# A change to a kernel

A Trainium2 kernel in Tile. Each change is traced through the code before it is run; then its result is given, and at the end why.

## The inputs

From the reference program:

~~~python
D_MODEL = 1024
BATCH = 1
SEQ = 512
DEPTH = 2
N_A_LAYERS = DEPTH // 2
N_B_LAYERS = DEPTH - N_A_LAYERS
HEAD_DIM = 64
RWKV_HEADS = D_MODEL // HEAD_DIM
DECAY_LORA = 64
AAA_LORA = 64
GATE_LORA = 160
ATTN_HEADS = D_MODEL // HEAD_DIM
KV_HEADS = 4
GROUP = ATTN_HEADS // KV_HEADS
WINDOW = 128
BLOCK = 128
D_FF = 2816
CONV_WIDTH = 3
RMS_EPS = 1e-6
GN_EPS = 64e-5
NEG_INF = -1e30
CHUNK = 64
Q_BLOCK = 128
N_BUCKETS = 32
MAX_DISTANCE = 128
A_HEADS = 4
A_HEAD_DIM = 64
A_V_DIM = 2 * A_HEAD_DIM
A_WIDTH = A_HEADS * A_V_DIM
B_HEADS = 8
B_HEAD_DIM = 64
B_WIDTH = B_HEADS * B_HEAD_DIM
IDX_HEADS = 8
IDX_DIM = 64
TOPK_MAX = 256
BIAS_HEADS = A_HEADS + B_HEADS
L0_WIDTH = A_WIDTH + B_WIDTH
L0_SIZES = (A_HEADS * 2 * A_HEAD_DIM, A_HEADS * 2 * A_HEAD_DIM, A_WIDTH,
            B_WIDTH, B_HEAD_DIM, B_HEAD_DIM,
            IDX_HEADS * IDX_DIM, IDX_DIM, IDX_HEADS,
            L0_WIDTH)
L0_COLS = sum(L0_SIZES)
C_HEADS = 16
C_NOPE = 64
C_ROPE = 32
C_V = 64
def setup_inputs(seed=0):
    out = dict(first_inputs(seed))
    for name, value in second_inputs(seed + 1).items():
        if name != "x":
            out[name + "_2"] = value
    return out
def setup_inputs(seed=0):
    import zlib
    import numpy as np
    out = dict(_drawn_inputs(seed))
    spreads = {}
    factors = {'w_decay1': 8.0,
     'w_decay2': 8.0,
     'sinks': 8.0,
     'conv_b': 3.357,
     'rel_bias_2': 3.871,
     'e_norm_2': 8.0,
     'e_lam_q1_2': 8.0,
     'e_lam_k1_2': 8.0,
     'e_lam_q2_2': 8.0,
     'e_lam_k2_2': 8.0,
     'e_subln_2': 8.0,
     'o_norm_2': 8.0,
     'o_q_norm_2': 8.0,
     'o_kv_norm_2': 8.0,
     'final_norm_2': 2.829}
    for name, (base, spread) in spreads.items():
        noise = np.random.default_rng([zlib.crc32(name.encode()), seed]).standard_normal(out[name].shape)
        drawn = base * np.exp(spread * noise) if base else spread * noise
        out[name] = __import__('jax').numpy.asarray(drawn.astype(out[name].dtype))
    for name, factor in factors.items():
        out[name] = (out[name] * factor).astype(out[name].dtype)
    return out
~~~

## The kernel

This version passes the check below. Parts that the changes do not touch are left out, as marked.

~~~python
import math
from contextlib import ExitStack, contextmanager
import numpy as np
import concourse.bass as bass
import concourse.tile as tile
from concourse import mybir
F32 = mybir.dt.float32
F32R = mybir.dt.float32r
AF = mybir.ActivationFunctionType
ALU = mybir.AluOpType
AX = mybir.AxisListType
PSUM = bass.MemoryType.PSUM
D = 1024
T = 512
VE = (1, 2)
KT = 8
TT = 4
# ... lines 18 to 25 left out
VEC_COLS = {}
def _vec_layout():
    at = 0
# ... lines 29 to 35 left out
    ):
        VEC_COLS[name] = (at, n)
        at += n
    return at
# ... lines 40 to 42 left out
def _ff_perm():
    idx = []
    for i in range(NF):
        idx.append(np.arange(i * 128, (i + 1) * 128))
        idx.append(FF + np.arange(i * 128, (i + 1) * 128))
# ... lines 48 to 60 left out
def _swa_perm():
    idx = []
    for gp in range(2):
        for hg in range(4):
            for e in range(2):
                head = (2 * gp + e) * 4 + hg
                idx.append(np.arange(head * 64, head * 64 + 64))
# ... lines 68 to 84 left out
def constants():
# ... lines 86 to 98 left out
    sel = np.zeros((40, 4, 128), np.float32)
    for j in range(4):
        sel[2 * j, j, :64] = 1
        sel[2 * j + 1, j, 64:] = 1
    sel[32:] = sel[:8]
    c["c_sel"] = sel.reshape(40, 512)
# ... lines 105 to 123 left out
def layout(inp):
    g = {k: np.asarray(v) for k, v in inp.items()}
# ... lines 126 to 141 left out
    for n, (at, w) in VEC_COLS.items():
        allv[:, at : at + w] = _cols(vec[n])
# ... lines 144 to 149 left out
    a["w_v"] = _tm(g["w_rkv"][0, 2], 512)
# ... lines 151 to 169 left out
    at = np.cumsum([0, 512, 512, 512, 512, 64, 64, 512, 64, 8, 1024])
    p = [w[:, at[i] : at[i + 1]] for i in range(10)]
# ... lines 172 to 196 left out
    return {k: np.ascontiguousarray(v) for k, v in a.items()}
def run(gen):
    for _ in gen:
        pass
def woven(*gens):
    live = list(gens)
# ... lines 203 to 211 left out
def interleave(*gens):
    run(woven(*gens))
def even(*gens):
    for _, _, g in sorted(((k + 0.5) / n, i, g) for i, (g, n) in enumerate(gens) for k in range(n)):
        next(g, None)
    for g, _ in gens:
        run(g)
def take(gen, n):
    for _ in range(n):
        try:
            v = next(gen)
        except StopIteration:
            return
        yield v
def chain(*gens):
    for g in gens:
        yield from g
HALF = slice(0, 64), slice(64, 128)
class Net:
# ... lines 231 to 250 left out
    def nm(self, s):
        self.n += 1
        return f"{s}_{self.n}"
    def pool(self, name, bufs=1, space=None):
        kw = {"space": space} if space is not None else {}
        return self.tc.tile_pool(name=name, bufs=bufs, **kw)
    def ps(self):
        return self.pp.tile([128, 512], F32, tag="ps", name=self.nm("ps"))
# ... lines 259 to 261 left out
    def vec(self, name, j=0, w=1):
        at = VEC_COLS[name][0] + j
        return self.vecs[:, at : at + w]
# ... lines 265 to 285 left out
    def wload(self, src, cols):
        held = self.loaded.pop((src.tensor.name, src.offset, cols), None)
        if held:
            return held
        raw = self.wp.tile([128, 1024], F32, tag="wr", name=self.nm("wr"))
        wp = self.wx if self.wat == 2 else self.wp
        self.wat = (self.wat + 1) % self.wbufs
        hi = wp.tile([128, 1024], F32R, tag="wh", name=self.nm("wh"))
        lo = wp.tile([128, 1024], F32R, tag="wl", name=self.nm("wl"))
# ... lines 295 to 304 left out
        ps = self.ps()
# ... lines 306 to 310 left out
    def dense_fm(self, src, xs, tok=slice(0, T), then=None, hook=None, early=None, begun=None):
        n = len(xs)
        ps, hi, lo, k = begun or (self.ps(), None, None, 0)
        at = 0
        while at < n:
            w = min(8, n - at) if n != 22 else min(8 if at == 0 else 7, n - at)
            if begun is None:
                hi, lo = self.wload(src[:, at * 128 : (at + w) * 128], w * 128)
            for j in range(k, w):
                c = slice(j * 128, j * 128 + 128)
                self.mm3(ps[:, tok], hi[:, c], lo[:, c], xs[at + j][0][:, tok], xs[at + j][1][:, tok], at + j == 0, at + j == n - 1)
                if hook:
                    hook()
                if early is not None and at + j == n - 6:
                    self.ahead(early, early.shape[1])
            at += w
        if then is not None and (then.tensor.name, then.offset, min(1024, then.shape[1])) not in self.loaded:
# ... lines 328 to 330 left out
    def dense_tm(self, src, xs, width, evac, tts=range(TT), load=None):
        n = len(xs)
        pss = {tt: self.ps() for tt in tts}
        step = 1024 // width
        for at in range(0, n, step):
            w = min(step, n - at)
            hi, lo = (load or self.wload)(src[:, at * width : (at + w) * width], w * width)
            for tt in tts:
                t = slice(tt * 128, tt * 128 + 128)
                for j in range(w):
                    c = slice(j * width, (j + 1) * width)
                    self.mm3(pss[tt][:, :width], xs[at + j][0][:, t], xs[at + j][1][:, t], hi[:, c], lo[:, c],
                             at + j == 0, at + j == n - 1)
                if at + w == n:
                    evac(tt, pss[tt])
                yield
    def dense_first(self, name, n=6):
# ... lines 348 to 350 left out
        pss = [self.ps() for _ in range(n)]
# ... lines 352 to 355 left out
        def part(w, j, tok):
            for m in range(n):
                c = slice(m * 128, m * 128 + 128)
                for i, (a, b) in enumerate(((0, 0), (0, 1), (1, 0))):
                    self.nc.tensor.matmul(pss[m][:, tok], w[a][:, c], xs[j][b][:, tok], start=j == 0 and i == 0 and tok.start == 0, stop=j == KT - 1 and i == 2,
                                          skip_group_check=True)
        ws = []
        for j in range(split):
            ws.append(self.wload(src[j], n * 128))
# ... lines 365 to 379 left out
        self.first = pss, rr, self.rstd_row(rr)
# ... lines 381 to 395 left out
    def rstd_a(self, acc, n, tts=range(TT)):
        nc = self.nc
        p4 = self.ps()
        for tt in tts:
            nc.tensor.matmul(p4[:, tt : tt + 1], acc[:, tt * 128 : tt * 128 + 128], self.ones[:, 0:1], start=True, stop=True)
        return self.rstd_b(p4, n, tts)
    def rstd_b(self, p4, n, tts=range(TT)):
        nc = self.nc
        a, b = tts[0], tts[-1] + 1
        rs = self.sp.tile([128, TT], F32, tag="rs", name=self.nm("rs"), bufs=2)
        nc.vector.tensor_scalar(out=rs[:, a:b], in0=p4[:, a:b], scalar1=1.0 / n, scalar2=EPS, op0=ALU.mult, op1=ALU.add)
        rr = self.sp.tile([128, TT], F32, tag="rr", name=self.nm("rr"), bufs=4)
        nc.gpsimd.tensor_tensor(out=rr[:, a:b], in0=rs[:, a:b], in1=self.mhalf[:, a:b], op=ALU.pow)
        return rr
    def rstd_row(self, rr, tts=range(TT)):
        row = self.ps()
        for tt in tts:
            self.nc.tensor.matmul(row[:, tt * 128 : tt * 128 + 128], rr[:, tt : tt + 1].to_broadcast([128, 128]), self.ident, start=True, stop=True)
# ... lines 414 to 441 left out
    def project(self, src, xs, gain, yg, nxt, whole, name):
        nc = self.nc
        acc = self.sp.tile([128, T], F32, tag="ssacc", name=self.nm("acc"), bufs=2)
        H = [slice(0, T // 2), slice(T // 2, T)]
# ... lines 446 to 448 left out
        for i, (m, tok) in enumerate(jobs):
# ... lines 450 to 469 left out
    def finish(self, f, yg, acc):
        nc = self.nc
        tok = slice(f * T // 2, (f + 1) * T // 2)
        tts = range(2 * f, 2 * f + 2)
        rr = self.rstd_a(acc, D, tts)
        yield
        row = self.rstd_row(rr, tts)
# ... lines 477 to 499 left out
    def run(self, upto=99):
        nc = self.nc
        with self.pool("const") as cp, self.pool("res") as self.rp, self.pool("xn") as self.xp, self.pool("ss") as self.sp, \
                self.pool("psum", bufs=8, space=PSUM) as self.pp, self.pool("dram", space=bass.MemoryType.DRAM) as self.dp, ExitStack() as es:
            self.cp = cp
            self.ident = cp.tile([128, 128], F32, name="ident")
            self.vecs = cp.tile([128, NVEC], F32, name="vecs")
            self.ones = cp.tile([128, 1], F32, name="ones")
            nc.vector.memset(self.ones, 1.0)
            self.mhalf = cp.tile([128, 64], F32, name="mhalf")
            nc.vector.memset(self.mhalf, -0.5)
            self.wp = es.enter_context(self.pool("w", bufs=2))
            self.wbufs, self.wat = 2, 0
            self.rwkv()
            self.wx = es.enter_context(self.pool("wx"))
            self.wbufs = 3
            self.dump("x1", self.x)
            if upto <= 1:
                return self.finish_x()
            self.ffn(0, "ng10")
            self.dump("x2", self.x)
            if upto <= 2:
                return self.finish_x()
            self.swa()
            self.dump("x3", self.x)
            if upto <= 3:
                return self.finish_x()
            self.ffn(1, "e_norm")
            self.dump("x4", self.x)
            if upto <= 4:
                return self.finish_x()
            self.diffdsa()
            self.dump("x5", self.x)
            if upto <= 5:
                return self.finish_x()
            self.mla()
    def finish_x(self):
        self.nc.sync.dma_start(out=self.out, in_=self.x)
    def rwkv(self):
        nc = self.nc
        with ExitStack() as es:
# ... lines 541 to 546 left out
            hv = kp.tile([128, 32], F32, name="hv")
            t12 = [kp.tile([128, T], F32R, tag=f"t12{i}", name=f"t12{i}") for i in range(3)]
            sel = self.sp.tile([40, 4, 128], F32R, tag="ssacc", name="sel", bufs=2)
            krT = [self.sp.tile([40, T], F32R, tag=tag, name=f"krT{hf}", bufs=bufs) for hf, (tag, bufs) in enumerate((("ssacc", 2), ("rowsb", 1)))]
            blk2 = kp.tile([128, 2], F32, name="blk2")
            nc.sync.dma_start(out=blk2, in_=self.i["c_blk2"])
            rblk = kp.tile([128, 8, 16], F32, name="rblk")
            nc.gpsimd.memset(rblk, 0.0)
            t3 = [kp.tile([128, T], F32R, name=f"t3{m}") for m in range(3)]
            rk = [kp.tile([128, 4, 2, 2, 256], F32, tag=f"rk{hf}", name=f"rk{hf}") for hf in range(2)]
            KB = [t[:].rearrange("p j a b c -> p j (a b c)").rearrange("p j (c x) -> p j c x", x=128) for t in rk]
# ... lines 558 to 560 left out
            with self.pool("rw_mix") as mp:
# ... lines 562 to 566 left out
                nc.vector.tensor_scalar(out=hv[:, :8], in0=self.vec("wd0", 0, 8), scalar1=0.5, scalar2=None, op0=ALU.mult)
                nc.vector.tensor_scalar(out=hv[:, 8:], in0=self.vec("wd0", 8, 24), scalar1=-0.5, scalar2=None, op0=ALU.mult)
                row = self.rstd_row(rr)
                for m in range(8):
                    nc.gpsimd.tensor_tensor(out=rblk[:, m, 2 * m : 2 * m + 2], in0=blk2, in1=self.vec("r_k", m).to_broadcast([128, 2]), op=ALU.mult)
# ... lines 572 to 581 left out
                pss = [self.ps() for _ in range(6)]
                for j in range(KT):
# ... lines 584 to 586 left out
                    R.append(mix(0, j))
                    hi, lo = self.wload(self.i["w_rg"][j], 768)
                    for m in range(6):
                        c = slice(m * 128, m * 128 + 128)
                        self.mm3(pss[m], hi[:, c], lo[:, c], R[j][0], R[j][1], j == 0, j == KT - 1)
                def keep_raw(n, m, ps):
                    nc.scalar.activation(rk[m // 4][:, m % 4, :, "rk".index(n)], ps[:].rearrange("p (a b) -> p a b", a=2), AF.Copy)
                Wd = []
                for m in range(KT):
                    keep_raw("r", m, pss[m] if m < 6 else self.dense_fm(self.i["w_r"][m - 6], R))
                    mix(2, m, A[m])
                    if m >= 3:
                        Wd.append(mix(1, m - 3))
                Wd += [mix(1, j) for j in range(5, KT)]
                ps = self.dense_fm(self.i["w_l1"][0], Wd)
                tmp = mp.tile([128, T], F32, tag="mt", name="t1", bufs=3)
                nc.scalar.activation(tmp, ps, AF.Tanh)
                nc.scalar.activation(t12[0], tmp, AF.Copy)
                nc.vector.tensor_tensor(out=t12[2][:64], in0=tmp[:64], in1=t12[0][:64].bitcast(F32), op=ALU.subtract)
                norms = self.rwkv_norms(mp, rk, sel, blk2, krT)
                Wa, Wg = [], []
                for m in range(KT):
                    keep_raw("k", m, self.dense_fm(self.i["w_k"][m], A))
                    Wa.append(mix(4, m))
                    if m >= 3:
                        Wg.append(mix(5, m - 3))
                    next(norms)
                ps = self.dense_fm(self.i["w_l1"][1], Wa)
                next(norms)
                Wg += [mix(5, j) for j in range(5, KT)]
                nc.scalar.activation(t12[1], ps, AF.Copy)
                nc.vector.tensor_tensor(out=t12[2][64:], in0=ps[64:], in1=t12[1][64:].bitcast(F32), op=ALU.subtract)
                for m in range(2):
                    ps = self.dense_fm(self.i["w_g1"][m], Wg)
                    if m == 0:
                        XV = self.xp.tile([128, KT, T], F32, tag="xh", name="XV")
                    for j in range(4 * m, 4 * m + 4):
                        mix(3, j, XV[:, j])
                    n = (128, 64)[m]
                    sg = mp.tile([128, T], F32, tag="mt", name="sg", bufs=3)
                    nc.scalar.activation(sg[:n], ps[:n], AF.Tanh, scale=0.5)
                    nc.vector.tensor_scalar(out=sg[:n], in0=sg[:n], scalar1=0.5, scalar2=0.5, op0=ALU.mult, op1=ALU.add)
                    if m == 0:
                        self.split(t3[0][:], t3[1][:], sg)
                    else:
                        nc.scalar.activation(t3[2][:64], sg[:64], AF.Copy)
                        nc.vector.tensor_tensor(out=t3[2][32:64], in0=sg[32:64], in1=t3[2][32:64].bitcast(F32), op=ALU.subtract)
                run(norms)
            up = es.enter_context(self.pool("rw_uv"))
            UV = [up.tile([128, 8, 512], F32, tag=f"uv{hf}", name=f"UV{hf}") for hf in range(2)]
            PRt = [[up.tile([128, 4, 2, 128], F32, tag=f"pr{hf}{tt}", name=f"PR{hf}{tt}") for tt in range(2)] for hf in range(2)]
            PRx = self.rp.tile([128, 2, 8, 2, 128], F32, tag="x", name="PRx")
            PR = [[PRt[hf][c // 2][:, :, c % 2] if c < 4 else PRx[:, c // 2 - 2, 4 * hf : 4 * hf + 4, c % 2] for c in range(8)] for hf in range(2)]
            DC = [up.tile([128, 4, 8], F32, name=f"DC{hf}") for hf in range(2)]
# ... lines 641 to 660 stand in the diff
            ARx = self.xp.tile([128, 2, 2, 2, 8, 64], F32, tag="xh", name="ARx")
            AR = [[ARt[hf][c // 2][:, c % 2] if c < 4 else ARx[:, c // 2 - 2, hf, c % 2] for c in range(8)] for hf in range(2)]
# ... lines 663 to 669 stand in the diff
                nc.sync.dma_start(out=gnp[hf], in_=self.i["gn"][:, hf * 512 : hf * 512 + 512].partition_broadcast(128))
            ypl = [[((up, f"pr{hf}{f}"), (ap, f"ar{hf}{f}")) for f in range(2)] for hf in range(2)]
            Z = [lambda hf=hf: kp.tile([128, 512], F32, tag=f"t12{hf}", name=self.nm("Z")) for hf in range(2)]
            y = [[None, None], [None, None]]
            scan = self.rwkv_scan(ap, Z, AB, AR, KB, PR, DC, UV, bon, gnp, t3, w2, ypl, y)
            run(take(scan, 12))
            with self.after(self.mark.values()):
                run(sol[1])
            run(take(scan, 4))
            w2 += [self.wload(self.i["w_g2"][hf], 1024) for hf in range(2)]
            while not next(scan):
                pass
            yg = kp.tile([128, KT, T], F32, tag="rk0", name="yg")
            W = kp.tile([128, 2, 2, 1024], F32R, tag="rk1", name="W")
            acc = self.sp.tile([128, T], F32, tag="ssacc", name="acc", bufs=2)
            def out(f):
                tok = slice(f * 256, f * 256 + 256)
                def load(m):
                    if f:
                        return self.wload(self.i["w_or"][m], 1024)
                    raw = self.wp.tile([128, 1024], F32, tag="wr", name=self.nm("wr"))
                    nc.sync.dma_start(out=raw, in_=self.i["w_or"][m])
                    self.split(W[:, m % 2, 0], W[:, m % 2, 1], raw[:])
                    return W[:, m % 2, 0], W[:, m % 2, 1]
                nxt = load(0)
                for m in range(KT):
                    ps = self.ps()[:, :256]
                    hi, lo = nxt
                    if m < KT - 1:
                        nxt = load(m + 1)
                    if f and m < 4:
                        for j in (2 * m, 2 * m + 1):
                            nc.sync.dma_start(out=self.x[:, j], in_=self.i["x"][:, j])
                    if f and m == 4:
                        self.pre_start("ng02")
                    if f and m >= 4:
                        for _ in range(2):
                            next(fin[0], None)
                    for j in range(KT):
                        c = slice(j * 128, j * 128 + 128)
                        yh, yl = y[j // 4][f]
                        self.mm3(ps, hi[:, c], lo[:, c], yh[:, j % 4], yl[:, j % 4], j == 0, j == KT - 1)
                        if j % 4 == 3:
                            yield
                    nc.scalar.activation(yg[:, m, tok], ps, AF.Copy, scale=self.vec("ng01", m))
                    if m == 0:
                        nc.scalar.activation(acc[:, tok], ps, AF.Square)
# ... lines 717 to 721 left out
            interleave((scan, 1), (out(0), 1))
            self.x = self.rp.tile([128, KT, T], F32, tag="x", name="x")
            run(out(1))
# ... lines 725 to 728 left out
    def rwkv_norms(self, mp, rk, sel, blk2, krT):
# ... lines 730 to 732 left out
        nc.scalar.activation(sel, raw, AF.Copy)
# ... lines 734 to 738 left out
        def sums(m, sq):
            for tt in range(TT):
                o = (m // 4 * 4 + tt) * 8 + 2 * (m % 4)
                nc.tensor.matmul(pn[:, o : o + 2], sq[:, tt // 2, tt % 2 * 128 : tt % 2 * 128 + 128], blk2, start=True, stop=True)
# ... lines 743 to 749 left out
        for m in range(8):
            sq = self.sp.tile([128, 2, 256], F32, tag="sssq", name=self.nm("sq"), bufs=2)
            nc.scalar.activation(sq, rk[m // 4][:, m % 4, :, 1], AF.Square, scale=self.vec("k_k", m))
# ... lines 753 to 761 left out
        for hf in range(2):
            pt = self.ps()
            for tt in range(TT):
                nc.tensor.transpose(pt[:40, tt * 128 : tt * 128 + 128], kr[:, hf * 4 + tt], self.ident)
            nc.scalar.activation(krT[hf], pt[:40], AF.Copy)
            nc.vector.tensor_tensor(out=krT[hf][32:40], in0=pt[32:40], in1=krT[hf][32:40].bitcast(F32), op=ALU.subtract)
        yield
    def rwkv_el(self, rk, KB, PRt, PRx, DC, bon, hv, t12, sel, rblk, krT):
# ... lines 770 to 772 left out
        with self.pool("rw_el") as ep:
# ... lines 774 to 776 left out
            for i in range(2):
                raw = self.wp.tile([128, 1024], F32, tag="wr", name=self.nm("l2"))
# ... lines 779 to 783 left out
                w2.append(w)
                yield
            pb = self.ps()
            items = [(m, f) for m in range(8) for f in range(2)]
            st = {}
            def tile(tag, bufs, w=W):
                return ep.tile([128, w], F32, tag=tag, name=self.nm(tag), bufs=bufs)
            def rates(i):
                m, f = items[i]
# ... lines 793 to 795 left out
                for q in range(2):
                    nc.tensor.matmul(ps[q][:, :W], w2[q][:, c], t12[q][:, tok], start=True, stop=False)
                    hi = slice(64 * q, 64 * q + 64)
                    nc.tensor.matmul(ps[q][:, :W], w2[q][hi, c], t12[2][hi, tok], start=False, stop=True)
                nc.tensor.matmul(ps[0][:, W:], sel[:, m % 4], krT[m // 4][:, tok], start=True, stop=True)
                t0, t1 = tile("th0", 2), tile("th1", 3)
                nc.scalar.activation(t0, ps[0][:, :W], AF.Tanh, bias=hv[:, m : m + 1], scale=0.5)
                nc.scalar.activation(t1, ps[1][:, :W], AF.Tanh, bias=hv[:, 8 + m : 9 + m], scale=-0.5)
                st[i] = dict(t0=t0, t1=t1, row=ps[0][:, W:], r=rk[m // 4][:, m % 4, f, 0], k=rk[m // 4][:, m % 4, f, 1])
            def decay(i):
                m, f = items[i]
# ... lines 807 to 814 left out
                nc.scalar.activation(d["t"], d["t1"], AF.Identity, scale=hv[:, 24 + m : 25 + m], bias=hv[:, 24 + m : 25 + m])
                E1 = d["E1"] = ep.tile([128, 4, 65], F32, tag="E1", name=self.nm("E1"), bufs=2)
# ... lines 817 to 820 left out
            def scaled(i):
                m, f = items[i]
# ... lines 823 to 827 left out
                if f:
                    parts = [(PRx[:, :, m], slice(0, 4))]
                else:
                    parts = [(PRt[m // 4][q][:, m % 4], slice(2 * q, 2 * q + 2)) for q in range(2)]
                for pr, cs in parts:
                    n = cs.stop - cs.start
                    dims = [list(x) for x in pr.ap[1:-2]]
                    at = lambda off, step: bass.AP(pr.tensor, pr.offset + off, [pr.ap[0]] + dims + [[step, 2], [1, 64]])
                    sh = (lambda a: a.rearrange("p (a b) t -> p a b t", b=2)) if n == 4 else (lambda a: a)
                    nc.gpsimd.tensor_tensor(out=at(0, 192), in0=sh(v3(d["r"])[:, cs]), in1=sh(E1[:, cs, 1:]), op=ALU.mult)
                    nc.gpsimd.tensor_tensor(out=at(64, 64), in0=sh(v3(d["kk"][:])[:, cs]), in1=sh(E1[:, cs, :64]), op=ALU.mult)
                d["rb"] = tile("rb", 2)
                nc.gpsimd.tensor_tensor(out=d["rb"], in0=d["r"], in1=k2, op=ALU.mult)
                nc.gpsimd.tensor_copy(DC[m // 4][:, m % 4, 4 * f : 4 * f + 4], E1[:, :, 64])
                kb = KB[m // 4][:, m % 4, 4 * f : 4 * f + 4]
# ... lines 843 to 848 left out
            def bonus(i):
                m, f = items[i]
                nc.tensor.matmul(pb[:16, f * W : f * W + W], rblk[:, m], st[i]["rb"], start=i == 0, stop=m == 7, skip_group_check=True)
            n = len(items)
# ... lines 853 to 866 left out
            for tt in range(TT):
                nc.tensor.transpose(pt[:, tt * 16 : tt * 16 + 16], pbs[:, tt * 128 : tt * 128 + 128], self.ident[:16, :16])
            for hf in range(2):
                nc.vector.tensor_copy(bon[hf], pt[:, : 16 * TT].rearrange("p (a b) -> p a b", a=TT)[:, :, 8 * hf : 8 * hf + 8])
    def rwkv_a(self, g, KB, PR, AB, AR, UV, rmask):
        nc = self.nc
        late = None
        def values(hf, ci, AK):
            pv = [self.ps(), self.ps()]
            for h in range(8):
                hc = slice(h * 64, h * 64 + 64)
                for par in range(2):
                    kr, zr = slice(64 * par, 64 * par + 64), slice(64 * (1 - par), 64 * (1 - par) + 64)
                    nc.tensor.matmul(pv[par][zr, hc], AK[kr, (h % 2) * 4 + h // 2], UV[hf][kr, 2 * ci + par, hc], start=True, stop=True)
            for par in range(2):
                zr = slice(64 * (1 - par), 64 * (1 - par) + 64)
                nc.scalar.activation(UV[hf][zr, 2 * ci + par], pv[par][zr], AF.Copy)
        AB.append(self.xp.tile([128, 2, 2, 8, 64], F32, tag=f"xl{g}", name=f"AB{g}"))
        for hf, ci in ((hf, ci) for ci in (2 * g, 2 * g + 1) for hf in range(2)):
            AK = self.sp.tile([128, 8, 64], F32, tag="ssacc", name=self.nm("AK"), bufs=2)
            for par in range(2):
                c = 2 * ci + par
                kr, zr = slice(64 * par, 64 * par + 64), slice(64 * (1 - par), 64 * (1 - par) + 64)
                rc, pc = kr, zr
                ps = [self.ps(), self.ps()]
                for j in range(4):
                    for e in range(2):
                        r = slice(64 * e, 64 * e + 64)
                        nc.tensor.matmul(ps[e][:, j * 128 : j * 128 + 128], KB[hf][r, j, c], PR[hf][c][r, j], start=True, stop=True)
                for e in range(2):
                    p3 = ps[e][:].rearrange("p (j t) -> p j t", j=4)
                    he = slice(4 * e, 4 * e + 4)
                    nc.scalar.activation(AB[g][zr, ci % 2, hf, he], p3[zr, :, pc], AF.Copy)
                    nc.vector.tensor_tensor(out=AK[kr, he], in0=p3[kr, :, pc], in1=rmask[kr, :64].unsqueeze(1).to_broadcast([64, 4, 64]), op=ALU.mult)
                    if g:
                        nc.scalar.activation(AR[hf][c][:, he], p3[:, :, rc], AF.Copy)
                    else:
                        nc.vector.tensor_tensor(out=AR[hf][c][:, he], in0=p3[:, :, rc], in1=rmask[:, 64:].unsqueeze(1).to_broadcast([128, 4, 64]), op=ALU.mult)
                if g:
                    nc.gpsimd.tensor_tensor(out=AR[hf][c], in0=AR[hf][c], in1=rmask[:, 64:].unsqueeze(1).to_broadcast([128, 8, 64]), op=ALU.mult)
                yield
            if late:
                values(*late)
            late = hf, ci, AK
            yield
        values(*late)
        yield
    def rwkv_t(self, KB, chunks):
        for c in chunks:
            for t in KB:
                pk = self.ps()
                for j in range(4):
                    self.nc.tensor.transpose(pk[:, j * 128 : j * 128 + 128], t[:, j, c], self.ident)
                self.nc.scalar.activation(t[:, :, c], pk[:].rearrange("p (j x) -> p j x", j=4), AF.Copy)
                yield
    def rwkv_solve(self, AB, g, eng):
        nc = self.nc
        AB = AB[g]
        nc.gpsimd.memset(AB[32:64, :, :, :, :32], 0.0)
        nc.gpsimd.memset(AB[96:, :, :, :, :32], 0.0)
        tags = ("wr", "wr") if eng is nc.vector else ("wh", "wl")
        M = self.wp.tile([128, 32, 32], F32, tag=tags[0], name=self.nm("M"))
        X = self.wp.tile([128, 32, 32], F32, tag=tags[1], name=self.nm("X"))
        if eng is nc.vector:
            tmp = self.sp.tile([128, T], F32, tag="rowsb", name=self.nm("tmp"))
        else:
            tmp = self.wp.tile([128, T], F32, tag="wl", name=self.nm("tmp"))
        Af = AB.rearrange("p c f h t -> p (c f h) t")
# ... lines 935 to 947 left out
        X1 = self.wp.tile([128, 32, 32], F32, tag="wr", name=self.nm("X1"))
# ... lines 949 to 955 left out
        G = self.wp.tile([128, 32, 32], F32, tag="wr", name=self.nm("G"))
        for g in range(2):
            gs = slice(16 * g, 16 * g + 16)
            ps = [self.ps(), self.ps()]
            for p in range(16):
                for i, r0 in enumerate((0, 64)):
# ... lines 962 to 964 left out
            for i, r0 in enumerate((0, 64)):
# ... lines 966 to 968 left out
        for g in range(2):
            gs = slice(16 * g, 16 * g + 16)
            ps = [self.ps(), self.ps()]
            for p in range(16):
                for i, r0 in enumerate((0, 64)):
# ... lines 974 to 976 left out
            for i, r0 in enumerate((0, 64)):
# ... lines 978 to 980 left out
    def rwkv_scan(self, ap, Zf, AB, AR, KBt, PR, DC, UV, bon, gnp, t3, w2, ypl, y):
# ... lines 982 to 989 left out
        def state_in(hf, c):
            kr, zr = rows(c)
            p = pz[hf, c] = self.ps()
            for j in range(4):
                nc.tensor.matmul(p[:, j * 128 : j * 128 + 128], PR[hf][c][:, j], S[hf][:, j], start=j == 0, stop=True, skip_group_check=True)
            Z[hf, c] = Zf[hf]()
            self.mark["v"] = nc.vector.tensor_tensor(out=Z[hf, c][zr], in0=p[zr], in1=UV[hf][zr, c], op=ALU.add)
        def solved(hf, c):
# ... lines 998 to 1000 left out
            z = Z[hf, c][zr] if c else UV[hf][zr, c]
            for h in range(8):
                mm = nc.tensor.matmul(pz[hf, c][zr, hsl[h]], AB[c // 4][zr, c // 2 % 2, hf, hA[h]], z[:, hsl[h]], start=True, stop=True, skip_group_check=True)
            self.mark["t"], self.mark["s"] = mm, nc.scalar.activation(UV[hf][zr, c], pz[hf, c][zr], AF.Copy)
        def state_out(hf, c):
# ... lines 1006 to 1010 left out
            for j in range(4):
                for e in range(2):
                    r = slice(64 * e, 64 * e + 64)
                    nc.tensor.matmul(p[r, j * 64 : j * 64 + 64], KBt[hf][:, j, c, r], UV[hf][:, c, hsl[2 * j + e]], start=c == 0, stop=True,
                                     skip_group_check=True)
            for e in range(2):
                r = slice(64 * e, 64 * e + 64)
                nc.vector.tensor_tensor(out=S[hf][r, :, r], in0=p[r, :256].rearrange("p (j i) -> p j i", j=4),
                                        in1=DC[hf][r, :, c : c + 1].to_broadcast([64, 4, 64]), op=ALU.mult)
        def output(hf, c):
            kr, zr = rows(c)
            for h in range(8):
                nc.tensor.matmul(pz[hf, c][kr, hsl[h]], AR[hf][c][:, hA[h]], UV[hf][:, c, hsl[h]], start=c == 0, stop=True, skip_group_check=True)
# ... lines 1024 to 1026 left out
            if c % 2:
                posts.append((hf, self.rwkv_post(hf, c // 2, ap, ysb[hf], UV[hf], bon[hf], gnp[hf], t3, w2, y, ypl[hf])))
# ... lines 1029 to 1067 left out
    def rwkv_post(self, hf, tt, ap, yc, UV, bon, gnp, t3, w2, y, ypl):
        nc = self.nc
        tok = slice(tt * 128, tt * 128 + 128)
# ... lines 1071 to 1084 left out
        for par in range(2):
            r = slice(64 * par, 64 * par + 64)
            nc.gpsimd.tensor_tensor(out=bv[r], in0=UV[r, 2 * tt + par].rearrange("p (h i) -> p h i", h=8),
                                    in1=bon[r, tt].unsqueeze(2).to_broadcast([64, 8, 64]), op=ALU.mult)
# ... lines 1089 to 1107 left out
        f = tt // 2
        if tt % 2 == 0:
            y[hf][f] = [pool.tile([128, 4, 256], F32R, tag=tag, name=self.nm("y")) for pool, tag in ypl[f]]
        tk = slice(tt % 2 * 128, tt % 2 * 128 + 128)
# ... lines 1112 to 1116 left out
    def ffn(self, l, nxt):
        nc = self.nc
        with self.pool("ff_hid") as hp:
            hid = self.hilo(hp, NF, "hid")
            with self.pool("ff_up") as up:
                pss, _, row = self.first
                row = self.row_sb(row)
                for i in range(NF):
                    au = []
                    for s in range(2):
                        m = 2 * i + s
                        ps = pss[m] if m < 6 else self.dense_fm(self.i["w_up"][l, m - 6], self.xs, then=self.i["w_up"][l, m - 5] if m < 2 * NF - 1 else self.i["w_down"][l, 0])
# ... lines 1129 to 1135 left out
                        au.append(t)
# ... lines 1137 to 1141 left out
    def swa(self):
        nc = self.nc
        ident = self.ident
        with self.pool("sw_a") as ap, ExitStack() as es:
# ... lines 1146 to 1148 left out
            V = ap.tile([128, TT, 256], F32, name="V")
# ... lines 1150 to 1189 left out
            def values(it):
                gp, blk = it
                k0 = 0 if blk else 1
                S = SS.pop(it)
                PT = {}
                for e in range(2):
                    for kc in range(k0, 2):
                        pt = self.ps()
                        for hg in range(4):
                            o = (kc - k0) * 128
                            nc.tensor.transpose(pt[:, hg * 128 : hg * 128 + 128], S[:, e, hg, o : o + 128], ident)
                        PT[e, kc] = op.tile([128, 512], F32, tag="PT", name=self.nm("PT"), bufs=6)
                        nc.scalar.activation(PT[e, kc], pt, AF.Copy)
                        yield
                po = self.ps()
                for kc in range(k0, 2):
                    for e in range(2):
                        g = 2 * gp + e
                        nc.tensor.matmul(po[64 * e : 64 * e + 64], V[:, blk - 1 + kc, g * 64 : g * 64 + 64], PT[e, kc], start=kc == k0, stop=kc == 1)
                    yield
                q = slice(blk * 128, blk * 128 + 128)
                oh, ol = out[gp]
                self.split(oh[:, :, q], ol[:, :, q], po[:].rearrange("p (h q) -> p h q", h=4))
                yield
# ... lines 1214 to 1229 left out
            items = [(gp, blk) for gp in range(2) for blk in range(TT)]
            with self.pool("sw_p") as pp:
                pss, rr, row = self.first
# ... lines 1233 to 1236 left out
                for m in range(2):
# ... lines 1238 to 1241 left out
                    for i in range(3 * m, 3 * m + 3):
                        query(i, pss[i], pp)
                even((self.dense_tm(self.i["w_kv"][0], xk, 256,
                                    lambda tt, ps: nc.scalar.activation(V[:, tt], ps[:, :256], AF.Copy, scale=rr[:, tt : tt + 1])), 8), (scores(items[0]), 9))
# ... lines 1246 to 1248 left out
            begun = chain(*(self.begin(self.i["w_oa"], [(out[0][0][:, j], out[0][1][:, j]) for j in range(4)], m, 4) for m in range(2)))
            for i in range(1, 9):
                live = [(values(items[i - 1]), 7)]
                if i < 8:
                    live.append((scores(items[i]), 9))
                if i < 4:
                    live.append((take(q67, 6), 6))
                if i == 4:
                    run(q67)
                    oh, ol = self.out_hilo()
                    out[1] = oh[:, :4], ol[0]
                if i > 4:
                    live.append((take(begun, 2), 2))
                even(*live)
            run(begun)
# ... lines 1264 to 1267 left out
    def submin(self, out, ps, mask, mn, first=3e38):
# ... lines 1269 to 1284 left out
    def bias_tile(self, h, pool, tag, bufs=1):
# ... lines 1286 to 1299 left out
    def diffdsa(self):
        nc = self.nc
        with self.pool("e_keep") as kp, ExitStack() as es:
# ... lines 1303 to 1306 left out
            va = kp.tile([128, TT, 512], F32, name="va")
            vb = kp.tile([128, TT, 128], F32, name="vb")
            gate = kp.tile([128, KT, T], F32, name="gate")
            sel = [None] + [kp.tile([128, 128 * (q + 1)], F32, name=f"sel{q}") for q in (1, 2, 3)]
# ... lines 1311 to 1315 left out
            with self.pool("e_p") as pp:
# ... lines 1317 to 1334 left out
                def index():
                    pt = self.ps()
                    for tt in range(TT):
                        t = slice(tt * 128, tt * 128 + 128)
                        nc.tensor.transpose(pt[:, t], vt[:, t], self.ident)
                    nc.scalar.activation(vb, pt[:].rearrange("p (a b) -> p a b", a=TT), AF.Copy)
# ... lines 1341 to 1346 left out
                    for qb in (3, 2, 1):
                        w = 128 * (qb + 1)
                        sc = sel[qb]
# ... lines 1350 to 1363 left out
                    for qb in (3, 2, 1):
                        yield from self.topk(sel[qb], sel[qb], qb)
# ... lines 1366 to 1377 left out
                run(side)
                oh, ol = None, None
                parts = self.diff_parts(ap, qa, ka, va, lam, subln, gate) + self.dsa_parts(ap, qb_, kb, vb, sel, gate)
                even((self.dense_tm(self.i["w_eva"][0], xn, 512,
                                    lambda tt, ps: nc.scalar.activation(va[:, tt], ps, AF.Copy, scale=rr[:, tt : tt + 1])), 16), parts[0][0])
            self.oh, self.ol = oh, ol = self.out_hilo()
            for i in range(len(parts)):
                live = [parts[i][1]]
                if i + 1 < len(parts):
                    live.append(parts[i + 1][0])
                if i and parts[i - 1][2]:
                    live.append(parts[i - 1][2])
# ... lines 1390 to 1393 left out
    def diff_parts(self, ap, qa, ka, va, lam, subln, gate):
        nc = self.nc
        ident = self.ident
        at = [128 * qb * (qb + 1) // 2 for qb in range(5)]
        SS, ST, PO = {}, {}, {}
        def scores(h):
# ... lines 1400 to 1402 left out
            def combine(qb):
                c = slice(at[qb], at[qb + 1])
# ... lines 1405 to 1408 left out
            for qb in range(TT):
                w = 128 * (qb + 1)
                q = slice(qb * 128, qb * 128 + 128)
                c = slice(at[qb], at[qb + 1])
# ... lines 1413 to 1424 left out
        def values(h):
            S, st = SS.pop(h), ST[h]
            po = PO[h] = self.ps()
            def turn(qb):
                pt = self.ps()
                for kc in range(qb + 1):
                    o = at[qb] + kc * 128
                    nc.tensor.transpose(pt[:, kc * 128 : kc * 128 + 128], S[:, 0, o : o + 128], ident)
                PT = self.wp.tile([128, T], F32, tag="wl", name=self.nm("PT"))
                nc.scalar.activation(PT[:, : 128 * (qb + 1)], pt[:, : 128 * (qb + 1)], AF.Copy)
                return PT
            PT = turn(0)
            yield
            for qb in range(TT):
                nxt = turn(qb + 1) if qb < 3 else None
                yield
                q = slice(qb * 128, qb * 128 + 128)
                for kc in range(qb + 1):
                    nc.tensor.matmul(po[:, q], PT[:, kc * 128 : kc * 128 + 128], va[:, kc, h * 128 : h * 128 + 128], start=kc == 0, stop=kc == qb,
                                     skip_group_check=True)
                sq = self.sp.tile([128, T], F32, tag="sssq", name=self.nm("sq"), bufs=2)
                nc.scalar.activation(sq[:, :128], po[:, q], AF.Square, scale=st[:, 2, 2 * qb : 2 * qb + 1], accum_out=st[:, 0, qb : qb + 1])
                PT = nxt
                yield
        def end(h):
# ... lines 1450 to 1458 left out
            for qb in range(TT):
# ... lines 1460 to 1464 left out
        return [((scores(h), 9), (values(h), 9), (end(h), 3)) for h in range(4)]
    def dsa_parts(self, ap, qb_, kb, vb, sel, gate):
# ... lines 1467 to 1469 left out
        def scores(n, qb):
# ... lines 1471 to 1477 left out
            def bias(i):
# ... lines 1479 to 1481 left out
                t = self.wp.tile([128, T], F32, tag="wr", name=self.nm("b2"))
                nc.gpsimd.tensor_tensor(out=t[:, :w], in0=bt, in1=sel[qb], op=ALU.add)
# ... lines 1484 to 1501 left out
        def values(qb):
            q = slice(qb * 128, qb * 128 + 128)
            S = SS.pop(qb)
            PT = {}
            def turn(kc):
                PT[kc] = self.wp.tile([128, 2, T], F32, tag="wl", name=self.nm("PT"))
                for e in range(2):
                    pt = self.ps()
                    for j in range(4):
                        nc.tensor.transpose(pt[:, j * 128 : j * 128 + 128], S[:, 4 * e + j, kc * 128 : kc * 128 + 128], ident)
                    nc.scalar.activation(PT[kc][:, e], pt, AF.Copy)
                    yield
            yield from turn(0)
            po = self.ps()
            for kc in range(qb + 1):
                if kc < qb:
                    yield from turn(kc + 1)
                for e in range(2):
                    nc.tensor.matmul(po[64 * e : 64 * e + 64], vb[:, kc, 8:72], PT[kc][:, e], start=kc == 0, stop=kc == qb)
                yield
            y = self.sp.tile([128, 4, 128], F32, tag="ssacc", name=self.nm("y"), bufs=2)
            nc.vector.tensor_tensor(out=y, in0=po[:].rearrange("p (h q) -> p h q", h=4), in1=gate[:, 4:, q], op=ALU.mult)
            self.split(self.oh[:, 4:, q], self.ol[1][:, :, q], y[:])
            yield
        return [((scores(n, qb), 9), (values(qb), 3 * qb + 4), None) for n, qb in enumerate((3, 2, 1, 0))]
    def mla(self):
        nc = self.nc
        ident = self.ident
        with self.pool("m_keep") as kp:
            gate = kp.tile([128, KT, T], F32, name="gate")
            V = kp.tile([128, TT, D], F32, name="V")
# ... lines 1533 to 1539 left out
            with self.pool("m_p") as pp:
# ... lines 1541 to 1546 left out
                pss, rr, row = self.first
# ... lines 1548 to 1551 left out
                def latent():
                    nc.vector.tensor_tensor(out=ktab, in0=ktab, in1=row, op=ALU.mult)
                    nc.vector.tensor_tensor(out=t, in0=pss[5], in1=ktab, op=ALU.mult)
                    for m in (0, 1, 2, 3, 4):
                        nc.vector.tensor_tensor(out=lat[:, m], in0=pss[m], in1=row, op=ALU.mult)
# ... lines 1557 to 1604 left out
                values = [self.dense_tm(self.i["w_ukv"][n], kl, 512,
                                        lambda tt, ps, n=n: nc.scalar.activation(V[:, tt, n * 512 : n * 512 + 512], ps, AF.Copy, scale=rrk[:, tt : tt + 1]))
                          for n in range(2)]
                even((chain(*values), 8), (chain(query(0), query(1)), 10))
            oh, ol = self.out_hilo()
            with self.pool("m_a") as ap:
                SS = {}
                at = [128 * qb * (qb + 1) // 2 for qb in range(5)]
                def scores(h):
                    qh, kh = qk.pop(h)
                    S = SS[h] = ap.tile([128, at[4]], F32, tag="S", name=self.nm("S"), bufs=4)
                    st = ap.tile([128, 3, 4], F32, tag="st", name=self.nm("st"), bufs=4)
                    def scale(qb):
                        c = slice(at[qb], at[qb + 1])
                        nc.vector.reciprocal(st[:, 2, qb : qb + 1], st[:, 1, qb : qb + 1])
                        nc.vector.tensor_scalar(out=S[:, c], in0=S[:, c], scalar1=st[:, 2, qb : qb + 1], scalar2=None, op0=ALU.mult)
                    for qb in range(TT):
                        w = 128 * (qb + 1)
                        c = slice(at[qb], at[qb + 1])
# ... lines 1624 to 1632 left out
                def values(j):
                    PT = {}
                    def turn(kc):
                        for e in range(2):
                            pt = self.ps()
                            c = slice(kc * 128, T)
                            for qb in range(kc, TT):
                                o = at[qb] + kc * 128
                                nc.tensor.transpose(pt[:, qb * 128 : qb * 128 + 128], SS[2 * j + e][:, o : o + 128], ident)
                            PT[kc, e] = ap.tile([128, T], F32, tag="PT", name=self.nm("PT"), bufs=5)
                            nc.scalar.activation(PT[kc, e][:, c], pt[:, c], AF.Copy)
                            yield
                    yield from turn(0)
                    po = self.ps()
                    for kc in range(TT):
                        if kc < 3:
                            yield from turn(kc + 1)
                        c = slice(kc * 128, T)
                        for e in range(2):
                            h = 2 * j + e
                            nc.tensor.matmul(po[64 * e : 64 * e + 64, c], V[:, kc, h * 64 : h * 64 + 64], PT[kc, e][:, c], start=kc == 0, stop=kc == 3,
                                             skip_group_check=True)
                        yield
                    y = ap.tile([128, T], F32, tag="y", name=self.nm("y"), bufs=2)
                    nc.vector.tensor_tensor(out=y, in0=po, in1=gate[:, j], op=ALU.mult)
                    self.split(oh[:, j], ol[j // 4][:, j % 4], y[:])
                    yield
                for p in range(9):
                    live = []
                    if p + 1 < 8:
                        live.append((chain(query(2 * p + 2), query(2 * p + 3)), 10))
                    if 0 <= p < 8:
                        live.append((chain(scores(2 * p), scores(2 * p + 1)), 10))
                    if 0 <= p - 1:
                        live.append((values(p - 1), 13))
                    even(*live)
            self.final([(oh[:, j], ol[j // 4][:, j % 4]) for j in range(KT)])
    def final(self, xs):
        nc = self.nc
        acc = self.sp.tile([128, T], F32, tag="ssacc", name=self.nm("acc"), bufs=2)
        H = [slice(0, T // 2), slice(T // 2, T)]
        jobs = [(m, slice(0, T)) for m in range(4)] + [(m, H[f]) for f in range(2) for m in range(4, KT)]
        with self.pool("fin") as fp:
            def end(f):
                tok, tts = H[f], range(2 * f, 2 * f + 2)
                rr = self.rstd_a(acc, D, tts)
                yield
                row = self.rstd_row(rr, tts)
# ... lines 1681 to 1687 left out
            for i, (m, tok) in enumerate(jobs):
# ... lines 1689 to 1692 left out
            run(fin[0])
            run(fin[1])
def emit(tc, ins, out, dbg=None, upto=99):
    Net(tc, ins, out, dbg).run(upto)
def kernel(**inputs):
# ... lines 1698 to 1701 left out
    ins = {n: nc.dram_tensor("in_" + n, a.shape, mybir.dt.from_np(a.dtype), kind="ExternalInput").ap() for n, a in arrays.items()}
# ... lines 1703 to 1705 left out
    r = run_bass_kernel_spmd(nc, [{"in_" + n: a for n, a in arrays.items()}], core_ids=[0])
    y = np.asarray(r.results[0]["out_y"])
    return np.ascontiguousarray(y.transpose(1, 0, 2).reshape(D, T).T)[None]
~~~

## The check

Each version is built for the chip and then run in the instruction-level simulator with its race detector on. The run must end, and the outputs must be finite and agree with the reference within bounds. A version can fail by a data race, a semaphore race, a deadlock, NaN or inf, wrong values, a read of memory that it has not written, or a refusal by the build. The simulator fills memory that was never written with NaN and refuses most reads of bytes that still belong to an earlier tile. Tile gives a tile its slot at its first write; tiles of one tag take their slots in the order in which the code first writes them, while other ready work may be reordered; a deadlock over slots is found when the kernel is built.

## Change 1, to the kernel above

~~~diff
--- before.py
+++ after.py
@@ -641,20 +641,26 @@
             bon = [up.tile([128, TT, 8], F32, name=f"bon{hf}") for hf in range(2)]
             rmask = up.tile([128, 128], F32, name="rmask")
             nc.sync.dma_start(out=rmask, in_=self.i["c_rmask"])
-            def values(hf, tts, tags):
-                pss = {tt: self.ps() for tt in tts}
-                for at in range(0, KT, 2):
-                    w = self.wp.tile([128, 1024], F32, tag=tags[at // 2 % len(tags)], name=self.nm("wv"))
-                    nc.sync.dma_start(out=w, in_=self.i["w_v"][hf, :, at * 512 : at * 512 + 1024])
-                    for tt, ps in pss.items():
+            wv = {}
+            def values(hf, tts):
+                if hf not in wv:
+                    wv[hf] = []
+                    for q, tag in enumerate((("wr", "wr", "wh", "wl"), ("wh", "wl", "wh", "wl"))[hf]):
+                        wv[hf].append(self.wp.tile([128, 1024], F32, tag=tag, name=self.nm("wv")))
+                        nc.sync.dma_start(out=wv[hf][q], in_=self.i["w_v"][hf, :, q * 1024 : q * 1024 + 1024])
+                for tt in tts:
+                    ps = self.ps()
+                    for q in range(4):
                         for j in range(2):
-                            nc.tensor.matmul(ps, XV[:, at + j, tt * 128 : tt * 128 + 128], w[:, j * 512 : j * 512 + 512], start=at + j == 0, stop=at + j == KT - 1)
-                        if at + 2 == KT:
+                            nc.tensor.matmul(ps, XV[:, 2 * q + j, tt * 128 : tt * 128 + 128], wv[hf][q][:, j * 512 : j * 512 + 512],
+                                             start=q + j == 0, stop=q == 3 and j == 1)
+                        if q == 3:
                             nc.scalar.activation(UV[hf][:64, 2 * tt], ps[:64], AF.Copy)
                             nc.scalar.activation(UV[hf][64:, 2 * tt + 1], ps[64:], AF.Copy)
                         yield
-            early = chain(values(0, range(TT), ("wr", "wh", "wl")), values(1, range(2), ("wr", "wh", "wl")))
-            interleave((early, VE[0]), (self.rwkv_el(rk, KB, PRt, PRx, DC, bon, hv, t12, sel, rblk, krT), VE[1]))
+            el = self.rwkv_el(rk, KB, PRt, PRx, DC, bon, hv, t12, sel, rblk, krT)
+            run(take(el, 2))
+            interleave((chain(values(0, range(TT)), values(1, range(2))), VE[0]), (el, VE[1]))
             AB = []
             ap = es.enter_context(self.pool("rw_scan"))
             ARt = [[ap.tile([128, 2, 8, 64], F32, tag=f"ar{hf}{tt}", name=f"AR{hf}{tt}") for tt in range(2)] for hf in range(2)]
@@ -663,7 +669,7 @@
             gnp = [ap.tile([128, 2, 512], F32, tag=f"gnp{hf}", name=f"gnp{hf}") for hf in range(2)]
             run(self.rwkv_a(0, KB, PR, AB, AR, UV, rmask))
             sol = [self.rwkv_solve(AB, g, (nc.vector, nc.gpsimd)[g]) for g in range(2)]
-            interleave((chain(values(1, range(2, 4), ("wh", "wl")), self.rwkv_a(1, KB, PR, AB, AR, UV, rmask), self.rwkv_t(KB, range(7))), 1), (sol[0], 2))
+            interleave((chain(values(1, range(2, 4)), self.rwkv_a(1, KB, PR, AB, AR, UV, rmask), self.rwkv_t(KB, range(7))), 1), (sol[0], 2))
             run(take(sol[1], 35))
             w2 = []
             for hf in range(2):
~~~

### Trace

1. Hunks in order.
   - `values` loses its `tags` argument. A dictionary `wv` now keeps four [128, 1024] F32 weight tiles per `hf`: tags wr, wr, wh, wl for hf 0 and wh, wl, wh, wl for hf 1.
   - The loop nest turns over, with tt outside and q inside, and one `ps` bank per tt replaces a bank per tt held together.
   - `start`/`stop` are rewritten in q and j.
   - `rwkv_el` is created first, advanced by `run(take(el, 2))`, and then interleaved.
   - The second call becomes `values(1, range(2, 4))`, which reuses `wv[1]`.

2. Arithmetic of the product. Before, `at` ran 0, 2, 4, 6 and the DMA read columns `at * 512` to `at * 512 + 1024`. Now q runs 0..3 and reads `q * 1024 : q * 1024 + 1024`.
   - q=0: columns 0..1023, `XV[:, 0]` and `XV[:, 1]`.
   - q=2: columns 2048..3071, `XV[:, 4]` and `XV[:, 5]`.
   - q=3: columns 3072..4095, `XV[:, 6]` and `XV[:, 7]`.

   Weight columns `j * 512` pair with block 2q + j as before. The operands are the same F32 kinds from SBUF, and the output is 512 fp32, one bank. The contraction order per bank is unchanged.

3. Does `start=q + j == 0` parse as intended? Addition binds tighter than comparison, so it is true at (0, 0) only. `stop=q == 3 and j == 1` is true at the last matmul only. Each tt has its own bank, so its single start clears no other group's bits. The Trainium skill's PSUM page says `first_mm` clears the bits of the whole bank over the written quadrants, and no other group lives in this bank. Eight matmuls accumulate, one of them with start.

4. Evacuation. `if q == 3` comes after the j loop, so both copies to `UV` read a finished sum. Rows :64 go to chunk 2tt and rows 64: to chunk 2tt+1. For tt=3 those are chunks 6 and 7, inside the size 8 of `UV`. The yield count stays at 4 per tt: 16 for hf 0, 8 for `values(1, range(2))` and 8 for the final call.

5. Generator handling. `take` calls `next(gen)` on `el` and does not close it when it ends, so `el` survives. The first two yields of `rwkv_el` are those after `w2.append(w)` in `for i in range(2)`; no earlier yield is printed, though a few lines in between are left out. After them `el` stands before `pb = self.ps()` and its pool `rw_el` is open. Nothing in `values` opens a pool, so nesting is kept. The interleave then resumes `el` where it stopped.

6. Slots of wr, of which `wp` has two. First-write order is now: l2 raw 0, l2 raw 1 (from `take`), then `wv[0][0]` and `wv[0][1]`. Could the long-lived `wv[0]` tiles starve the l2 loads? They come after them in code order, so the l2 tiles get slots first and are given up once `w` is made. Both `wv[0]` wr tiles then stay until tt=3 of hf 0. The next printed wr writers are M and X of `sol[0]`, long after that last read. No cycle.

7. Slots of wh and wl, two each. `wv[0]` takes one of each. `wv[1]` wants two of each, written together on the first `next` of `values(1, range(2))`.
   - Its first wh can take a free slot.
   - Its second waits for `wv[0][2]`, last read at tt=3, q=2.
   - The wl tag follows the same path through `wv[0][3]`, last read at tt=3, q=3.

   The matmuls of `values(0)` all precede and depend on nothing from `wv[1]`, so, once the l2 tiles have their slots (item 6), these slots come free. Earlier wload tiles in the mixing phase are also finished reading. The `dense_fm` calls printed in `rwkv` pass neither `then` nor `early`, so no prefetched pair is seen to linger.

8. The tile `w` in `rwkv_el` is made on left-out lines. Could it sit in wh and wl and block `wv[1]`? Suppose one wh and one wl are held by w2 until item 15. The second pair of `wv[1]` then waits for the last `rates` matmuls. The `values(1)` work that can begin holds two PSUM banks, since tt=0 and tt=1 start on the first pair. `pb` takes one and each `rates` at least two more, of eight. `rates` reads nothing that `values(1)` writes, so it can proceed and release w2. What lies there stays unseen, but no cycle follows from the printed lines.

9. PSUM pressure overall. Old `values(0)` held four banks across all of its steps; the new one holds the bank in progress plus any still evacuating. `self.ps()` falls inside the tt loop and its first write follows at q=0. Demand falls, so slot waits on the `ps` tag loosen.

10. `wv[1]` held across `rwkv_a(0)`. That generator allocates `xl0`, `ssacc` and `ps`, none from `wp`. Its UV reads for g=0 cover chunks 0..3, filled by tt 0 and 1 of both halves. It therefore neither needs wh/wl nor reads unwritten chunks.

11. Last call. `hf not in wv` is false for 1, so the tiles of the earlier call are read with no new DMA. They still own their slots, because a tile is released only after all accessors, and no printed wh/wl writer lies between. In the same interleave `sol[0]` on `nc.vector` takes M, X from wr and `tmp` from rowsb, later X1 and G from wr. `sol[1]`, with M in wh and X and tmp in wl, first runs at `run(take(sol[1], 35))`, after the eight steps of `values(1, range(2, 4))`. Its claims come after the last read of `wv[1][3]`.

12. XV lifetime. XV holds tag xh, later retaken by ARx. ARx is first written in `rwkv_a(1)`, for c >= 4, which the chain puts after `values(1, range(2, 4))`. The last XV read, tt=3 and q=3, precedes it. Tile orders the reuse by its own waits, DMA writes into the weight slots included.

13. Weighing. The arithmetic, masks and row targets agree with the old loops, and PSUM use shrinks. The riskiest access is the set of four `wv[1]` tiles kept over two calls and filling both wh and both wl slots. It closes because `values(0)` needs nothing from `wv[1]`, the l2 tiles get their `wr` slots first, and `sol[1]` starts only after `values(1, range(2, 4))`. The remaining doubt is the left-out slot use in `rwkv_el` and `rwkv_solve`. The forecast is a pass.

Verdict before the run: it passes the check (chance of passing: 87 in 100).

### Result

The version passed the check.

## Why change 1 passed

A near version deadlocked:

~~~text
DeadlockException: Deadlock detected!
Tile l2_219_1194 (needed by I-1195, InstDMACopy from kernel.py::783) is waiting for a slot of tag 'wr' of pool 'w' (bufs=2); all of that tag's slots are held by wv_214_1178, wv_215_1180.
Tile wv_396_1752 (needed by I-1753, InstDMACopy from kernel.py::650) is waiting for a slot of tag 'wh' of pool 'w' (bufs=2); all of that tag's slots are held by wv_216_1182, wv_394_1748.
Tile wv_397_1754 (needed by I-1755, InstDMACopy from kernel.py::650) is waiting for a slot of tag 'wl' of pool 'w' (bufs=2); all of that tag's slots are held by wv_217_1184, wv_395_1750.
[cut]
~~~

From that version to this one:

~~~diff
--- before.py
+++ after.py
@@ -659,5 +659,7 @@
                             nc.scalar.activation(UV[hf][64:, 2 * tt + 1], ps[64:], AF.Copy)
                         yield
-            interleave((chain(values(0, range(TT)), values(1, range(2))), VE[0]), (self.rwkv_el(rk, KB, PRt, PRx, DC, bon, hv, t12, sel, rblk, krT), VE[1]))
+            el = self.rwkv_el(rk, KB, PRt, PRx, DC, bon, hv, t12, sel, rblk, krT)
+            run(take(el, 2))
+            interleave((chain(values(0, range(TT)), values(1, range(2))), VE[0]), (el, VE[1]))
             AB = []
             ap = es.enter_context(self.pool("rw_scan"))
~~~

The dangerous place is the `wr` tag of pool `w`, which has two slots. The new `values` keeps its weight tiles in `wv` until the last tt, so `wv[0][0]` and `wv[0][1]` hold both `wr` slots until their last reads, in the thirteenth and fourteenth of its sixteen steps, while `rwkv_el` also needs `wr` for its two `l2` loads.

The line that keeps it right is `run(take(el, 2))`. It drives `el` past both `w2.append(w)` yields before `values` writes any tile, so both `l2` tiles come first in the order of first writes, and the long-lived pair follows.

The near version interleaved the two generators from the start. Its message shows `l2_219_1194` waiting for `wr`, held by `wv_214_1178` and `wv_215_1180`. It also shows `wv_396_1752` and `wv_397_1754` waiting for `wh` and `wl`, whose slots include `wv_216_1182` and `wv_217_1184`, tiles of the first set. The part of the cycle that keeps the first set from finishing is cut; likely the `ps` banks or engine order tie its matmuls to `rwkv_el` work that needs the unloaded `l2`.

The deciding rule, first writes in code order within a tag, is stated with the check; the message confirms the holders.

On a chip. No chip run of this version is shown, and a pass in the simulator leaves that open.

The trace in hindsight. Step 6 decided it: the `wv[0]` tiles "come after them in code order, so the l2 tiles get slots first". Step 7 closed the `wh`/`wl` wait only together with step 6.

Step 8 is a guess on left-out lines about where `w` sits. The message lists only `wv` tiles as holders of `wh` and `wl`, so in the near version `w` held neither slot at that point. Step 5's claim about the first two yields also leans on a few left-out lines. Step 11 names no printed `wh`/`wl` writer between the two calls, and the printed code agrees.

The pass settles, for the build and simulator, the doubt about left-out slot use.

To carry over. When a change makes tiles of a shared Tile tag live longer, list every other generator that takes the same tag and check, in code order of first writes, that its short-lived tiles come before the long-lived ones fill all the slots, or that the long-lived ones reach their last reads independently of those short-lived tiles.
